# A change to a kernel

A Trainium2 kernel in Tile. Each change is traced through the code before it is run; then its result is given, and at the end why.

## The inputs

From the reference program:

~~~python
D_MODEL = 1024
BATCH = 1
SEQ = 128
DEPTH = 1
DEC_BATCH = 1
DEC_SEQ = 1024
PAST_LEN = 128
GRID_W = 64
POOL_GROUPS = 4
POOL_GROUP_WIDTH = 128
POOL_WIDTH = POOL_GROUPS * POOL_GROUP_WIDTH
POOL_WINDOWS = (2, 4, 8, 16)
LRU_WIDTH = D_MODEL
LRU_HEADS = 16
LRU_HEAD_DIM = LRU_WIDTH // LRU_HEADS
CONV_WIDTH = 4
CONV_LEFT = 2
LRU_C = 8.0
N_EXPERTS = 16
EXPERT_FF = 2048
CAPACITY_FACTOR = 2
N_MOD = 6
IN_WIDTH = POOL_WIDTH + LRU_WIDTH + 2 * D_MODEL
EPS = 1e-6
kernel_name = 'hybrid_pool_rglru_ecmoe_diffusion_step'
_drawn_inputs = setup_inputs
def setup_inputs(seed: int = 0) -> dict:
    key = jax.random.key(seed)
    ks = jax.random.split(key, 32)
    f32 = jnp.float32
    D, P, R, H, Dh, E, F = D_MODEL, POOL_WIDTH, LRU_WIDTH, LRU_HEADS, LRU_HEAD_DIM, N_EXPERTS, EXPERT_FF
    def nrm(k, shape, s):
        return jax.random.normal(k, shape, f32) * s
    a0 = jax.random.uniform(ks[19], (DEPTH, 2, R), f32, 0.9, 0.999)
    return {
        'x_prompt': nrm(ks[0], (BATCH, SEQ, D), 1.0),
        'x_sample': nrm(ks[1], (DEC_BATCH, DEC_SEQ, D), 1.0),
        'state_lru': nrm(ks[2], (DEC_BATCH, DEPTH, 2, R), 0.5),
        'c': nrm(ks[3], (DEC_BATCH, D), 1.0),
        'c_ctx': nrm(ks[4], (D,), 1.0),
        'norm1_g': 1.0 + nrm(ks[5], (DEPTH, D), 0.02),
        'norm2_g': 1.0 + nrm(ks[6], (DEPTH, D), 0.02),
        'final_g': 1.0 + nrm(ks[7], (D,), 0.02),
        'w_mod': nrm(ks[8], (DEPTH, D, N_MOD * D), 0.5 * D ** -0.5),
        'b_mod': nrm(ks[9], (DEPTH, N_MOD * D), 0.02),
        'w_in': nrm(ks[10], (DEPTH, D, IN_WIDTH), D ** -0.5),
        'pool_w': nrm(ks[11], (DEPTH, POOL_GROUPS, POOL_GROUP_WIDTH, POOL_GROUP_WIDTH), POOL_GROUP_WIDTH ** -0.5),
        'pool_scale': 1.0 + nrm(ks[12], (DEPTH, P), 0.02),
        'conv_w': nrm(ks[13], (DEPTH, CONV_WIDTH, R), CONV_WIDTH ** -0.5),
        'conv_b': nrm(ks[14], (DEPTH, R), 0.02),
        'lru_wr': nrm(ks[15], (DEPTH, 2, H, Dh, Dh), Dh ** -0.5),
        'lru_br': nrm(ks[16], (DEPTH, 2, R), 0.02),
        'lru_wi': nrm(ks[17], (DEPTH, 2, H, Dh, Dh), Dh ** -0.5),
        'lru_bi': nrm(ks[18], (DEPTH, 2, R), 0.02),
        'lru_lambda': jnp.log(a0) - jnp.log1p(-a0),
        'w_br_pool': nrm(ks[20], (DEPTH, P, D), P ** -0.5),
        'w_br_lru': nrm(ks[21], (DEPTH, R, D), R ** -0.5),
        'w_out': nrm(ks[22], (DEPTH, D, D), D ** -0.5),
        'router_w': nrm(ks[23], (DEPTH, D, E), D ** -0.5),
        'exp_w1': nrm(ks[24], (DEPTH, E, D, F), D ** -0.5),
        'exp_w3': nrm(ks[25], (DEPTH, E, D, F), D ** -0.5),
        'exp_w2': nrm(ks[26], (DEPTH, E, F, D), F ** -0.5),
    }
def setup_inputs(seed=0):
    import zlib
    import numpy as np
    out = dict(_drawn_inputs(seed))
    spreads = {}
    factors = {'state_lru': 6.698,
     'norm1_g': 3.91,
     'norm2_g': 8.0,
     'final_g': 7.812,
     'pool_scale': 8.0,
     'lru_br': 8.0,
     'lru_bi': 7.358,
     'conv_b': 3.486}
    for name, (base, spread) in spreads.items():
        noise = np.random.default_rng([zlib.crc32(name.encode()), seed]).standard_normal(out[name].shape)
        drawn = base * np.exp(spread * noise) if base else spread * noise
        out[name] = jnp.asarray(drawn.astype(out[name].dtype))
    for name, factor in factors.items():
        out[name] = (out[name] * factor).astype(out[name].dtype)
    return out
~~~

## The kernel

This version passes the check below. Parts that the changes do not touch are left out, as marked.

~~~python
from contextlib import ExitStack
import concourse.bass as bass
import concourse.tile as tile
from concourse import mybir
from concourse._compat import with_exitstack
from concourse.masks import make_identity
F32 = mybir.dt.float32
F32R = mybir.dt.float32r
BF16 = mybir.dt.bfloat16
I32 = mybir.dt.int32
U32 = mybir.dt.uint32
AF = mybir.ActivationFunctionType
OP = mybir.AluOpType
# ... lines 14 to 16 left out
P = 128
D = 1024
KD = D // P
SP = 128
SL = 1024
T = SP + SL
NT = T // P
CH = 384
NCH = T // CH
PW = 512
KP = PW // P
E = 16
FF = 2048
KF = FF // P
CAP = 128
PCAP = 16
S = CAP + PCAP
EPS = 1e-6
LW = 1161
LT = 1158
# ... lines 37 to 40 left out
def hybrid_step_kernel(ctx: ExitStack, tc: tile.TileContext, x_prompt, x_sample, state_lru, c, c_ctx,
# ... lines 42 to 45 left out
    V, A, G, PE, SY = nc.vector, nc.scalar, nc.gpsimd, nc.tensor, nc.sync
    def x_rows(i):
        return x_prompt[0] if i == 0 else x_sample[0, (i - 1) * P:i * P, :]
    const = ctx.enter_context(tc.tile_pool(name="const", bufs=1))
    dram = ctx.enter_context(tc.tile_pool(name="dram", bufs=1, space=DRAM))
    tpp = ctx.enter_context(tc.tile_pool(name="tpp", bufs=2, space=PSUM))
    ctx.enter_context(tc.manual_schedule())
    def tp_tile():
        return tpp.tile([P, 512], F32, name="tp")
    yh_d = dram.tile([KD, P, T], F32R, name="yh_d")
    yl_d = dram.tile([KD, P, T], F32R, name="yl_d")
    m_d = dram.tile([KD, P, T], F32, name="m_d")
    g2_d = dram.tile([KD, P, T], F32, name="g2_d")
    rows_d = dram.tile([8, D], F32, name="rows_d")
# ... lines 60 to 67 stand in the diff
    par_a = ini.tile([P, P], F32, name="par_a")
    par_b = ini.tile([P, P], F32, name="par_b")
    def flat(ap, n):
        return bass.AP(tensor=ap.tensor, offset=ap.offset, ap=[[P, n], [1, P]])
    IA, ofs = {}, 0
    for nm, ap, n in (("c", c, 8), ("ctx", c_ctx, 8), ("n1", norm1_g, 8), ("n2", norm2_g, 8),
                                     ("cw", conv_w, 32), ("cb", conv_b, 8), ("br", lru_br, 16),
                                     ("bi", lru_bi, 16), ("lam", lru_lambda, 16)):
        IA[nm] = ofs
        A.dma_start(par_a[ofs:ofs + n], flat(ap, n))
        ofs += n
    n_a = ofs
    IB, ofs = {}, 0
    for nm, ap, n in (("state", state_lru, 16), ("bm", b_mod, 48), ("ps", pool_scale, 4)):
        IB[nm] = ofs
        A.dma_start(par_b[ofs:ofs + n], flat(ap, n))
        ofs += n
    n_b = ofs
    ident = const.tile([P, P], F32, name="ident")
# ... lines 87 to 114 stand in the diff
    l_a = ini.tile([P, 16], F32, name="l_a")
    l_e = ini.tile([P, 16], F32, name="l_e")
    l_z = ini.tile([P, 16], F32, name="l_z")
    l_q = ini.tile([P, 16], F32, name="l_q")
    def softplus():
        A.activation(l_a, lamc, AF.Abs)
        A.activation(l_e, l_a, AF.Exp, scale=-1.0)
        V.tensor_scalar(l_z, l_e, 2.0, None, op0=OP.add)
        V.reciprocal(l_z, l_z)
        V.tensor_tensor(l_z, l_e, l_z, op=OP.mult)
        V.tensor_tensor(l_q, l_z, l_z, op=OP.mult)
# ... lines 126 to 129 left out
        V.tensor_tensor(l_a, l_a, l_z, op=OP.mult)
        V.tensor_scalar(l_e, lamc, -1.0, 0.0, op0=OP.mult, op1=OP.max)
        V.scalar_tensor_tensor(l_a, l_a, 2.0, l_e, op0=OP.mult, op1=OP.add)
        V.tensor_scalar(pk, l_a, 8.0, None, op0=OP.mult)
# ... lines 134 to 147 left out
    modc = const.tile([P, 3, 2, 16], F32, name="modc")
    s1 = const.tile([P, 2, KD], F32, name="s1")
    modcol = const.tile([P, 8, KD], F32, name="modcol")
    st_c = const.tile([P, 2, KD], F32, name="st_c")
    ss1 = const.tile([P, NT], F32, name="ss1")
    ss2 = const.tile([P, NT], F32, name="ss2")
    ss3 = const.tile([P, NT], F32, name="ss3")
    rs1, go1 = rms(ss1, "a", NT)
# ... lines 156 to 159 left out
    def acc_tile():
        return acc.tile([P, 3, 512], F32, name="a3")
    def split(raw):
        hi = wp.tile([P, 1024], F32R, name="hi")
        lo = wp.tile([P, 1024], F32R, name="lo")
        sh = list(raw.shape[1:])
        h, l = hi, lo
        if len(sh) == 2:
            h = hi[:, :sh[0] * sh[1]].rearrange("p (a b) -> p a b", a=sh[0])
            l = lo[:, :sh[0] * sh[1]].rearrange("p (a b) -> p a b", a=sh[0])
        A.copy(h, raw)
# ... lines 171 to 177 stand in the diff
        PE.matmul(out, wlo, xhi, start=False, stop=last)
    hn_hi = big.tile([P, KD, T], F32R, name="hn_hi", tag="H1")
    hn_lo = big.tile([P, KD, T], F32R, name="hn_lo", tag="H2")
    wm = w_mod[0]
    pmod = ExitStack()
    mrp = pmod.enter_context(tc.tile_pool(name="mrp", bufs=1, side="right"))
    def mod_cols(g, a0, na, mrow):
        t = tp_tile()
        for a in range(na):
            PE.transpose(t[:, 4 * a:4 * a + 4], mrow[:, a * P:(a + 1) * P], ident[:4, :4])
        tv = t[:, :4 * na].rearrange("p (a r) -> p a r", r=4)
        bm = col_b[:, IB["bm"] + g * 16 + a0:IB["bm"] + g * 16 + a0 + na]
        mtmp = mrp.tile([P, na, 2], F32, name="mtmp", bufs=2)
        V.tensor_tensor(mtmp, tv[:, :, 0:2], bm[:, :, None].to_broadcast([P, na, 2]), op=OP.add)
        V.tensor_tensor(modc[:, g, :, a0:a0 + na].rearrange("p z a -> p a z"), tv[:, :, 2:4], mtmp, op=OP.add)
# ... lines 193 to 239 stand in the diff
            dense_chunk(a3, w, kt, xh, xl, ch)
        return a3
    p0 = ExitStack()
    xsp = p0.enter_context(tc.tile_pool(name="xsp", bufs=1))
    xs = xsp.tile([P, NT, D], F32, name="xs")
    junk = xsp.tile([P, D], F32, name="junk")
    wraw = []
    def load_wm(q):
        r = xsp.tile([P, 1024], F32, name="wraw", bufs=7)
        SY.dma_start(r, wm[(q // 2) * P:(q // 2 + 1) * P, (q % 2) * 1024:(q % 2 + 1) * 1024])
        wraw.append(r)
    def load_x(i):
        SY.dma_start(xs[:, i, :], x_rows(i))
# ... lines 253 to 293 stand in the diff
        if n % 2:
            V.tensor_copy(mrow[:, n * 512:(n + 1) * 512], src)
        else:
            A.copy(mrow[:, n * 512:(n + 1) * 512], src)
    mod_cols(0, 0, 16, mrow)
# ... lines 299 to 319 stand in the diff
    spl.pop(("v", 0))
    spl.pop(("v", 1))
    softplus()
# ... lines 323 to 329 stand in the diff
    for a, b in ((0, 2), (LL, LL + 2), (1156, LW)):
        G.memset(vpad[:, a:b], 0.0)
    graw = lp.tile([P, 4, P], F32, name="graw")
    G.memset(graw, 0.0)
    LR = {}
# ... lines 335 to 341 stand in the diff
        A.copy(vpad[:, 132:132 + 256], a3[:, 0, SP:CH])
        A.copy(vpad[:, 388:388 + 768].rearrange("p (a b) -> p a b", a=2), a3[:, 1:3, :CH])
    def conv(j):
        vc = lp.tile([P, LT], F32, name="vc", bufs=2)
        V.tensor_scalar(vc, vpad[:, 2:2 + LT], ca("cw", 16 + j), ca("cb", j), op0=OP.mult, op1=OP.add)
        for k, o in ((0, 0), (1, 1), (3, 3)):
            V.scalar_tensor_tensor(vc, vpad[:, o:o + LT], ca("cw", 8 * k + j), vc, op0=OP.mult, op1=OP.add)
        vhi = lp.tile([P, LT], F32R, name="vhi")
        vlo = lp.tile([P, LT], F32R, name="vlo")
        V.tensor_copy(vhi, vc)
        G.tensor_tensor(vlo, vc, vhi.bitcast(F32), op=OP.subtract)
        ghi = lp.tile([P, 4, P], F32R, name="ghi")
        glo = lp.tile([P, 4, P], F32R, name="glo")
        V.tensor_copy(ghi, graw)
        V.tensor_tensor(glo, graw, ghi.bitcast(F32), op=OP.subtract)
        if j + 1 < KD:
            load_gates(j + 1)
        LR[j] = (vc, vhi, vlo, ghi, glo)
    def gates(j):
        vc, vhi, vlo, ghi, glo = LR[j]
        gt = []
        for m in range(4):
            a3 = acc_tile()
# ... lines 365 to 371 stand in the diff
        tt = []
        for z in range(2):
            t = lp.tile([P, LT], F32, name="lt", bufs=2)
            A.activation(t, gt[z], AF.Tanh, scale=pk[:, 8 * z + j:8 * z + j + 1])
# ... lines 376 to 389 stand in the diff
                o, aa, uu = (t[:, a:b] for t in (tt[z], gt[z], gt[2 + z]))
                if z:
                    o, aa, uu = o[:, ::-1], aa[:, ::-1], uu[:, ::-1]
                V.tensor_tensor_scan(o, aa, uu, init, op0=OP.mult, op1=OP.add)
# ... lines 394 to 400 stand in the diff
            V.tensor_copy(yh[:, o:o + n], tt[0][:, a:b])
            G.tensor_tensor(yl[:, o:o + n], tt[0][:, a:b], yh[:, o:o + n].bitcast(F32), op=OP.subtract)
        G.dma_start(yh_d[j], yh)
        G.dma_start(yl_d[j], yl)
    ppk = ExitStack()
    pdp = ExitStack()
    pyh = ExitStack()
    PADL = 16 * 80
# ... lines 409 to 419 stand in the diff
        pool_sb["icp"] = icp = pp.tile([P, 4, P], F32, name="icp")
        for g, w in enumerate(WINDOWS):
            for t, n in ((icl, GW), (icp, P)):
                G.memset(t[:, g, :], 1.0 / w)
                for q in range(w // 2):
                    G.memset(t[:, g, q:q + 1], 1.0 / (q + w // 2))
                for q in range(n - w // 2 + 1, n):
                    G.memset(t[:, g, q:q + 1], 1.0 / (n - q + w // 2))
        pwr = pp.tile([P, 4, P], F32, name="pwr", tag="ph")
        G.dma_start(pwr, pool_w[0].rearrange("g c d -> c g d"))
        pool_sb["pwh"] = pwh = pp.tile([P, 4, P], F32R, name="pwh")
        pool_sb["pwl"] = pwl = pp.tile([P, 4, P], F32R, name="pwl")
        V.tensor_copy(pwh, pwr)
        V.tensor_tensor(pwl, pwr, pwh.bitcast(F32), op=OP.subtract)
    def pool_evac(g, a3):
        pp, ppad = pool_sb["pool"], pool_sb["pad"]
# ... lines 436 to 442 left out
        bufs = [pp.tile([P, PADT], F32, name=f"pw{i}") for i in range(2)]
# ... lines 444 to 453 left out
        V.tensor_tensor(pll, cl, icb, op=OP.mult)
        V.tensor_tensor(pll, pll, lat, op=OP.subtract)
# ... lines 456 to 458 left out
        plo = pp.tile([P, T], F32R, name="plo")
        V.tensor_copy(ph, pl)
        V.tensor_tensor(plo, pl, ph.bitcast(F32), op=OP.subtract)
        pool_sb[g] = (pl, ph, plo)
    def pool_mm(g):
        pl, ph, plo = pool_sb[g]
        a3 = acc_tile()
        for ch in range(NCH):
            cs = slice(ch * CH, (ch + 1) * CH)
            mm3(a3[:, ch, :CH], pool_sb["pwh"][:, g, :], pool_sb["pwl"][:, g, :], ph[:, cs], plo[:, cs], True, True)
# ... lines 469 to 485 stand in the diff
            V.scalar_tensor_tensor(modcol[:, 2 + z, :], modc[:, 2, z, :8], 1.0, col_a[:, IA["n2"]:IA["n2"] + KD],
                                   op0=OP.add, op1=OP.mult)
            V.tensor_copy(modcol[:, 4 + z, :], modc[:, 1, z, 8:])
            V.tensor_copy(modcol[:, 6 + z, :], modc[:, 2, z, 8:])
        t = tp_tile()
        PE.transpose(t[:64, :P], modcol.rearrange("p a b -> p (a b)"), ident)
        mr = mrp.tile([64, P], F32, name="mr", bufs=1)
        A.copy(mr, t[:64, :P])
        SY.dma_start(rows_d.rearrange("r (j q) -> (r j) q", q=P), mr)
    def gate_evac(a3):
        g = sgp.tile([P, T], F32, name="sg")
        A.activation(g.rearrange("p (a b) -> p a b", a=3), a3[:, :, :CH], AF.Sigmoid)
# ... lines 498 to 508 stand in the diff
            v_evac(va[1])
# ... lines 510 to 522 stand in the diff
                cs = slice(ch * CH, (ch + 1) * CH)
                G.dma_start(y_lo[:, :, cs], yl_d[:, :, cs].rearrange("k p t -> p k t"))
# ... lines 525 to 533 stand in the diff
            a3 = dense(w, KP, pool_sb["yh"], pool_sb["yl"])
        elif kind == "bl":
            a3 = acc_tile()
            hi, lo = w
            for ch in range(NCH):
                cs = slice(ch * CH, (ch + 1) * CH)
                for k in range(KD):
                    PE.matmul(a3[:, ch, :CH], hi[:, k, :], y_hi[:, k, cs], start=k == 0, stop=False)
                    PE.matmul(a3[:, ch, :CH], lo[:, k, :], y_hi[:, k, cs], start=False, stop=False)
            for ch in range(NCH):
                cs = slice(ch * CH, (ch + 1) * CH)
                for k in range(KD):
                    PE.matmul(a3[:, ch, :CH], hi[:, k, :], y_lo[:, k, cs], start=False, stop=k == KD - 1)
        else:
            a3 = dense(w, KD, hn_hi, hn_lo)
        for f in late:
            f()
        late = []
# ... lines 552 to 565 stand in the diff
                y_hi = yhp.tile([P, KD, T], F32R, name="y_hi")
                for k in range(KD):
                    G.dma_start(y_hi[:, k, :], yh_d[k])
        elif kind == "g2":
            A.dma_start(g2_d[j], gate_evac(a3))
            gates(j)
        elif kind == "bp":
            gv = g1s[j].rearrange("p (a b) -> p a b", a=3)
            V.tensor_tensor(gv, gv, a3[:, :, :CH], op=OP.mult)
            G.dma_start(m_d[j], g1s.pop(j))
# ... lines 576 to 592 left out
    wop = pyh.enter_context(tc.tile_pool(name="wop", bufs=1, reuse_waits="tile"))
# ... lines 594 to 601 left out
    for k in range(KD):
        for h in range(2):
            hs = slice(h * 512, (h + 1) * 512)
            A.copy(wo_hi[:, k, hs], wos[k][:, hs])
            (G if k % 4 == 3 else V).tensor_tensor(wo_lo[:, k, hs], wos[k][:, hs], wo_hi[:, k, hs].bitcast(F32),
                                                   op=OP.subtract)
        if k + 4 < KD:
            wos.append(raw_tile())
            SY.dma_start(wos[k + 4], w_out[0, (k + 4) * P:(k + 5) * P, :])
    pmod.close()
    wstk.close()
# ... lines 613 to 619 stand in the diff
        return bass.AP(tensor=rows_d.tensor, offset=rows_d.offset + r * D, ap=[[0, P], [1, D]])
    rw = tk.tile([P, KD, E], F32, name="rw", bufs=1)
    SY.dma_start(rw, router_w[0].rearrange("(k p) e -> p k e", p=P))
    g1r = [tk.tile([P, D], F32, name=f"g1r{z}", bufs=1) for z in range(2)]
    mrows = {}
    def load_mrows(z):
        mrows[z] = (tk.tile([P, D], F32, name="s2r", bufs=1), tk.tile([P, D], F32, name="t2r", bufs=1))
        SY.dma_start(mrows[z][0], row(2 + z))
        SY.dma_start(mrows[z][1], row(4 + z))
    for z in range(2):
# ... lines 630 to 632 left out
    def project(i, h):
        z = 1 if i else 0
        hs = slice(h * 512, (h + 1) * 512)
# ... lines 636 to 646 left out
        PE.matmul(out, xhi, whi, start=first, stop=False)
        PE.matmul(out, xlo, whi, start=False, stop=False)
        PE.matmul(out, xhi, wlo, start=False, stop=last)
    hns = {}
    def norm2(i):
        z = 1 if i else 0
        x2 = x2s[i]
        hn = tk.tile([P, D], F32, name="hn", bufs=2)
        A.activation(hn, x2, AF.Square, accum_out=ss2[:, i:i + 1])
        go2(slice(i, i + 1))
        V.scalar_tensor_tensor(hn, x2, rs2[:, i:i + 1], mrows[z][0], op0=OP.mult, op1=OP.mult)
        V.tensor_tensor(hn, hn, mrows[z][1], op=OP.add)
# ... lines 659 to 686 left out
    for i, h in steps:
        project(i, h)
        if h == 1:
            if done:
                router(done.pop())
            norm2(i)
            done.append(i)
    router(done.pop())
    ptk.close()
    pw.close()
    pyh.close()
    pdp.close()
# ... lines 699 to 705 stand in the diff
    V.tensor_reduce(mx, lg, axis=AX.X, op=OP.add)
    V.reciprocal(mx, mx)
    V.tensor_tensor(lg, lg, mx[:, :, None].to_broadcast([P, NT, E]), op=OP.mult)
    for g in range(3):
        t = tp_tile()
# ... lines 711 to 722 stand in the diff
            V.max(val[:, s], a)
# ... lines 724 to 735 stand in the diff
        es = slice(8 * g, 8 * g + 8)
        A.dma_start(pgv[:, g:g + 1], pval[es])
        A.dma_start(pgf[:, g:g + 1], pixf[es])
    choose(aff[:, SP:], lval, lidx, CAP)
    V.tensor_copy(lixf, lidx)
    t = tp_tile()
    PE.transpose(t[:, :E], lval, ident[:E, :E])
    PE.transpose(t[:, E:2 * E], lixf, ident[:E, :E])
    V.tensor_copy(lgi, t[:, E:2 * E])
# ... lines 745 to 756 stand in the diff
            for w in (exp_w1, exp_w3):
                for kh in range(2):
                    chunks.append(w[0, e, kh * 512:(kh + 1) * 512, fb * 512:(fb + 1) * 512])
        for db in range(2):
# ... lines 761 to 767 stand in the diff
            r = ep.tile([P, 4, 512], F32, name="raw", bufs=RB)
            SY.dma_start(r, chunks[n].rearrange("(k p) f -> p k f", p=P))
            raw[n] = r
    def split_chunk(n):
        if n >= NC:
            return
        r = raw.pop(n)
        hi = ep.tile([P, 4, 512], F32R, name="hi", bufs=HB)
        lo = ep.tile([P, 4, 512], BF16, name="lo", bufs=HB)
        A.copy(hi, r)
# ... lines 778 to 781 left out
    def x_fetch(src, idx, tag="xg"):
        xg = ep.tile([P, D], F32, name="xg", tag=tag, bufs=2 if tag == "rows" else 1)
        G.indirect_dma_start(out=xg, out_offset=None, in_=src,
                             in_offset=bass.IndirectOffsetOnAxis(ap=idx, axis=0))
        return xg
    def to_cols(xg, dst):
        for h in range(2):
            t = tp_tile()
            for k in range(4):
                PE.transpose(t[:, k * P:(k + 1) * P], xg[:, (4 * h + k) * P:(4 * h + k + 1) * P], ident)
            A.copy(dst[:, 4 * h:4 * h + 4, :], t.rearrange("p (a b) -> p a b", a=4))
    xps = {}
# ... lines 794 to 808 stand in the diff
        return x2, xb
    iot = ep.tile([P, P], F32, name="iot")
    G.iota(iot, pattern=[[1, P]], base=0, channel_multiplier=0, allow_small_or_imprecise_dtypes=True)
    yps = {}
    def products(wt, x2, xb, j, a, q, k0, first, last):
        o = a[:, q, :2 * S]
        js = slice(j * P, (j + 1) * P)
        nw = 4 * len(wt)
        for k in range(nw):
            PE.matmul(o, wt[k // 4][0][:, k % 4, js], x2[:, k0 + k, :], start=first and k == 0, stop=False)
# ... lines 819 to 821 left out
    def sums(a, dst):
        b = ep.tile([P, 2, S], F32, name="bs", bufs=3)
        A.copy(b, a[:, :, S:2 * S])
        V.tensor_tensor(dst, a[:, :, :S], b, op=OP.add)
    def acc_pair():
        return acc3.tile([P, 2, 512], F32, name="ac")
    def finish(e, ot):
        rows = ep.tile([P, D], F32, name="rows", bufs=2)
        for h in range(2):
# ... lines 831 to 837 stand in the diff
        if e % 8 == 7:
            g = e // 8
# ... lines 840 to 852 stand in the diff
    for n in range(RB):
        load_chunk(n)
    nxt = [0]
    def ahead(n):
# ... lines 857 to 863 stand in the diff
    prev = None
    for e in range(E):
        x2, xb = X.pop(e)
        hh = ep.tile([P, KF, 2 * S], F32R, name="hh")
        hb = ep.tile([P, KF, S], BF16, name="hb")
        if e + 1 < E:
            fetched = x_fetch(hn_d[:, :], lgn[:, e + 1:e + 2])
        for fb in range(4):
            hs = []
            for w in range(2):
# ... lines 874 to 882 left out
                base += 2
                if w == 0:
                    A.activation(h, h, AF.Silu)
                if prev is not None and fb == 0 and w == 0:
                    finish(*prev)
                    prev = None
            h1, h3 = hs
            fs = slice(4 * fb, 4 * fb + 4)
            V.tensor_tensor(h1, h1, h3, op=OP.mult)
# ... lines 892 to 899 stand in the diff
        for db in range(2):
            aa = [acc_pair() for _ in range(2)]
            for half in range(2):
                wt = [hl[base], hl[base + 1]]
                for q in range(4):
                    products(wt, hh, hb, q, aa[q // 2], q % 2, 8 * half, half == 0, half == 1)
                    if q % 2 == 1:
                        ahead(base + 5 + q // 2)
                        if half == 1:
# ... lines 909 to 914 stand in the diff
    finish(*prev)
    fg = ep.tile([P, D], F32, name="fg", tag="xg", bufs=1)
    A.dma_start(fg, bass.AP(tensor=final_g.tensor, offset=final_g.offset, ap=[[0, P], [1, D]]))
    for i in range(NT):
        if i == 0:
            x3 = x2p
        else:
            x3 = ep.tile([P, 4, 512], F32, name="raw", bufs=RB).rearrange("p a b -> p (a b)")[:, :D]
            SY.dma_start(x3, x3_d[(i - 1) * P:i * P, :])
        o = ep.tile([P, D], F32, name="rows", bufs=2)
        A.activation(o, x3, AF.Square, accum_out=ss3[:, i:i + 1])
# ... lines 926 to 933 left out
def kernel(**inputs):
# ... lines 935 to 941 left out
    for name in _INS:
        a = _np.ascontiguousarray(inputs[name])
        arrays[f"in_{name}_dram"] = a
        args.append(nc.dram_tensor(f"in_{name}_dram", a.shape, _mybir.dt.from_np(a.dtype), kind="ExternalInput").ap())
    for i, (shape, dtype) in enumerate(_OUTS):
        dt = _mybir.dt.from_np(_np.dtype(dtype))
        args.append(nc.dram_tensor(f"out_{i}_dram", shape, dt, kind="ExternalOutput").ap())
# ... lines 949 to 952 left out
~~~

## The check

Each version is built for the chip and then run in the instruction-level simulator with its race detector on. The run must end, and the outputs must be finite and agree with the reference within bounds. A version can fail by a data race, a semaphore race, a deadlock, NaN or inf, wrong values, a read of memory that it has not written, or a refusal by the build. The simulator fills memory that was never written with NaN and refuses most reads of bytes that still belong to an earlier tile. Tile gives a tile its slot at its first write; tiles of one tag take their slots in the order in which the code first writes them, while other ready work may be reordered; a deadlock over slots is found when the kernel is built.

## Change 1, to the kernel above

~~~diff
--- before.py
+++ after.py
@@ -60,8 +60,9 @@
     hn_d = dram.tile([T, D], F32, name="hn_d")
     x3_d = dram.tile([SL, D], F32, name="x3_d")
     wstk = ExitStack()
-    wp = wstk.enter_context(tc.tile_pool(name="wp", bufs=3, side="right"))
+    wp = wstk.enter_context(tc.tile_pool(name="wp", bufs=4, side="right"))
     p1 = ExitStack()
+    cnp = p1.enter_context(tc.tile_pool(name="cnp", bufs=1))
     big = p1.enter_context(tc.tile_pool(name="big", bufs=1))
     pst = ExitStack()
     ini = pst.enter_context(tc.tile_pool(name="ini", bufs=1))
@@ -87,28 +88,10 @@
     make_identity(nc, ident)
     col_a = const.tile([P, P], F32, name="col_a")
     col_b = const.tile([P, P], F32, name="col_b")
-    tpa = tp_tile()
-    PE.transpose(tpa[:, :n_a], par_a[:n_a], ident[:n_a, :n_a])
-    A.copy(col_a[:, :n_a], tpa[:, :n_a])
-    tpb = tp_tile()
-    PE.transpose(tpb[:, :n_b], par_b[:n_b], ident[:n_b, :n_b])
-    V.tensor_copy(col_b[:, :n_b], tpb[:, :n_b])
     def ca(nm, j):
         return col_a[:, IA[nm] + j:IA[nm] + j + 1]
     def cb(nm, j):
         return col_b[:, IB[nm] + j:IB[nm] + j + 1]
-    sil = const.tile([P, 2, KD], F32, name="sil")
-    A.activation(sil[:, 0, :], col_a[:, IA["ctx"]:IA["ctx"] + KD], AF.Silu)
-    A.activation(sil[:, 1, :], col_a[:, IA["c"]:IA["c"] + KD], AF.Silu)
-    zer = ini.tile([P, P], F32, name="zer")
-    G.memset(zer, 0.0)
-    cond = const.tile([P, KD, P], F32R, name="cond")
-    for k in range(KD):
-        V.tensor_copy(cond[:, k, :], zer)
-    for z in range(2):
-        V.tensor_copy(cond[:, :, z], sil[:, z, :])
-    for z in range(2):
-        V.tensor_tensor(cond[:, :, 2 + z], sil[:, z, :], cond[:, :, z].bitcast(F32), op=OP.subtract)
     lamc = col_a[:, IA["lam"]:IA["lam"] + 16]
     nk = const.tile([P, 16], F32, name="nk")
     pk = const.tile([P, 16], F32, name="pk")
@@ -171,7 +154,7 @@
         V.tensor_tensor(l, raw, h.bitcast(F32), op=OP.subtract)
         return h, l
     def raw_tile():
-        return wp.tile([P, 1024], F32, name="raw", bufs=4)
+        return wp.tile([P, 1024], F32, name="raw", bufs=3)
     def mm3(out, whi, wlo, xhi, xlo, first, last):
         PE.matmul(out, whi, xhi, start=first, stop=False)
         PE.matmul(out, whi, xlo, start=False, stop=False)
@@ -193,47 +176,49 @@
     seq = []
     for j in range(8):
         seq += [("v", j), ("g2", j)]
-    seq += [("g1", 0)] + [("p", j) for j in range(4)] + [("g1", 1), ("bp", 0), ("bp", 1)]
+    seq += [("g1", 0), ("p", 0), ("g1", 1), ("p", 1), ("p", 2), ("p", 3), ("bp", 0), ("bp", 1)]
     for j in range(2, 8):
         seq += [("g1", j), ("bp", j)]
-    seq += [("bl", j) for j in range(8)]
-    full = []
-    n = 0
-    for jb in seq:
-        if jb[0] != "v" and jb[0] != "g2" and n < 16:
+    full = [("v", 0), ("v", 1), ("g2", 0), ("g2", 1)]
+    for n, jb in enumerate(seq[4:]):
+        full.append(jb)
+        if n < 32:
             full.append(("m", n))
-            n += 1
-        full.append(jb)
-    seq = [("v", 0), ("v", 1), ("g2", 0), ("g2", 1)] + full[4:]
+    seq = full + [("bl", j) for j in range(8)]
     first = {"v": 512, "p": 0, "g1": 1536, "g2": 2560, "bp": 0, "bl": 0}
     need = []
     for i, (kind, j) in enumerate(seq):
         if kind == "m":
-            for h in range(2):
-                need.append((i, wm[h * 512:(h + 1) * 512, 2048 + j * 256:2048 + (j + 1) * 256], 4, 256, h))
+            q, h = divmod(j, 2)
+            need.append((i, wm[h * 512:(h + 1) * 512, 2048 + q * 256:2048 + (q + 1) * 256], 4, 256))
         else:
             w = w_br_pool[0] if kind == "bp" else w_br_lru[0] if kind == "bl" else w_in[0]
             c0 = first[kind] + j * P
-            need.append((i, w[:, c0:c0 + P], KP if kind == "bp" else KD, P, 0))
+            need.append((i, w[:, c0:c0 + P], KP if kind == "bp" else KD, P))
     raws, spl = {}, {}
     issued = [0]
     def issue(n):
         while issued[0] < min(n, len(need)):
-            i, w, kt, nc_, h = need[issued[0]]
+            i, w, kt, nc_ = need[issued[0]]
             v = raw_tile()[:, :kt * nc_].rearrange("p (k f) -> p k f", k=kt)
             SY.dma_start(v, w.rearrange("(k p) f -> p k f", p=P))
-            raws[i, h] = v
+            raws[i] = v
             issued[0] += 1
-    def do_split(i):
-        if seq[i][0] == "m":
-            spl[seq[i]] = [split(raws.pop((i, h))) for h in range(2)]
-        else:
-            spl[seq[i]] = split(raws.pop((i, 0)))
-    def dense_chunk(a3, w, kt, xh, xl, ch):
+    done_split = [0]
+    def do_split(n):
+        while done_split[0] < min(n, len(seq)):
+            i = done_split[0]
+            issue(i + 1)
+            spl[seq[i]] = split(raws.pop(i))
+            done_split[0] += 1
+            issue(i + 3)
+    def dense_chunk(a3, w, kt, xh, xl, ch, hook=None):
         hi, lo = w
         cs = slice(ch * CH, (ch + 1) * CH)
         for k in range(kt):
             mm3(a3[:, ch, :CH], hi[:, k, :], lo[:, k, :], xh[:, k, cs], xl[:, k, cs], k == 0, k == kt - 1)
+            if hook is not None:
+                hook(k)
     def dense(w, kt, xh, xl):
         a3 = acc_tile()
         for ch in range(NCH):
@@ -253,41 +238,70 @@
     for q in range(7):
         load_wm(q)
     mp = [acc_tile(), acc_tile()]
+    wsp = [split(wraw[q]) for q in range(2)]
+    tpa = tp_tile()
+    PE.transpose(tpa[:, :n_a], par_a[:n_a], ident[:n_a, :n_a])
+    A.copy(col_a[:, :n_a], tpa[:, :n_a])
+    tpb = tp_tile()
+    PE.transpose(tpb[:, :n_b], par_b[:n_b], ident[:n_b, :n_b])
+    V.tensor_copy(col_b[:, :n_b], tpb[:, :n_b])
+    sil = cnp.tile([P, 2, KD], F32, name="sil")
+    A.activation(sil[:, 0, :], col_a[:, IA["ctx"]:IA["ctx"] + KD], AF.Silu)
+    A.activation(sil[:, 1, :], col_a[:, IA["c"]:IA["c"] + KD], AF.Silu)
+    zer = ini.tile([P, P], F32, name="zer")
+    G.memset(zer, 0.0)
+    cond = cnp.tile([P, KD, P], F32R, name="cond")
+    for k in range(KD):
+        V.tensor_copy(cond[:, k, :], zer)
+    for z in range(2):
+        V.tensor_copy(cond[:, :, z], sil[:, z, :])
+    for z in range(2):
+        V.tensor_tensor(cond[:, :, 2 + z], sil[:, z, :], cond[:, :, z].bitcast(F32), op=OP.subtract)
+    def sq1(g):
+        for i in range(3 * g, 3 * g + 3):
+            A.activation(junk, xs[:, i, :], AF.Square, accum_out=ss1[:, i:i + 1])
+    def norm1(g):
+        go1(slice(3 * g, 3 * g + 3))
+        for i in range(3 * g, 3 * g + 3):
+            V.tensor_scalar(xs[:, i, :], xs[:, i, :], rs1[:, i:i + 1], None, op0=OP.mult)
     for q in range(2 * KD):
         k, h = divmod(q, 2)
-        hi, lo = split(wraw[q])
+        hi, lo = wsp[q] if q < 2 else split(wraw[q])
         if q + 7 < 2 * KD:
             load_wm(q + 7)
+        if q == 1:
+            for i in range(3):
+                load_x(i)
+        if q == 10:
+            sq1(0)
+        if q == 13:
+            norm1(0)
         for n in range(2):
             ch = 2 * h + n
             o = mp[ch // 3][:, ch % 3, :]
             PE.matmul(o, cond[:, k, :], hi[:, n * 512:(n + 1) * 512], start=k == 0, stop=False)
             PE.matmul(o, cond[:, k, :], lo[:, n * 512:(n + 1) * 512], start=False, stop=k == KD - 1)
         if q == 9:
-            for i in range(3):
-                load_x(i)
             issue(2)
             for i in range(3, NT):
                 load_x(i)
-    def norm1(g):
-        gs = slice(3 * g, 3 * g + 3)
-        for i in range(3 * g, 3 * g + 3):
-            A.activation(junk, xs[:, i, :], AF.Square, accum_out=ss1[:, i:i + 1])
-        go1(gs)
-        for i in range(3 * g, 3 * g + 3):
-            V.tensor_scalar(xs[:, i, :], xs[:, i, :], rs1[:, i:i + 1], None, op0=OP.mult)
-    def hn_chunk(ch):
+    def hn_cols(ch, k):
         cs = slice(ch * CH, (ch + 1) * CH)
-        for k in range(KD):
-            t = tp_tile()
-            for q in range(3):
-                PE.transpose(t[:, q * P:(q + 1) * P], xs[:, 3 * ch + q, k * P:(k + 1) * P], ident)
-            f = xsp.tile([P, CH], F32, name="hf", bufs=3)
-            for a, b, z in ([(0, SP, 0), (SP, CH, 1)] if ch == 0 else [(0, CH, 1)]):
-                sc, bi = s1[:, z, k:k + 1], modc[:, 0, z, k:k + 1]
-                A.activation(hn_hi[:, k, ch * CH + a:ch * CH + b], t[:, a:b], AF.Identity, bias=bi, scale=sc)
+        t = tp_tile()
+        for q in range(3):
+            PE.transpose(t[:, q * P:(q + 1) * P], xs[:, 3 * ch + q, k * P:(k + 1) * P], ident)
+        f = xsp.tile([P, CH], F32, name="hf", bufs=2)
+        for a, b, z in ([(0, SP, 0), (SP, CH, 1)] if ch == 0 else [(0, CH, 1)]):
+            sc, bi = s1[:, z, k:k + 1], modc[:, 0, z, k:k + 1]
+            if k % 3:
+                A.activation(f[:, a:b], t[:, a:b], AF.Identity, bias=bi, scale=sc)
+            else:
                 V.tensor_scalar(f[:, a:b], t[:, a:b], sc, bi, op0=OP.mult, op1=OP.add)
-            (G if k % 3 == 2 else V).tensor_tensor(hn_lo[:, k, cs], f, hn_hi[:, k, cs].bitcast(F32), op=OP.subtract)
+        if k % 3:
+            V.tensor_copy(hn_hi[:, k, cs], f)
+        else:
+            A.copy(hn_hi[:, k, cs], f)
+        (G if k % 3 == 2 else V).tensor_tensor(hn_lo[:, k, cs], f, hn_hi[:, k, cs].bitcast(F32), op=OP.subtract)
     mrow = xsp.tile([4, 2048], F32, name="mrow")
     for n in range(4):
         src = mp[n // 3][:4, n % 3, :]
@@ -299,21 +313,26 @@
     for z in range(2):
         V.scalar_tensor_tensor(s1[:, z, :], modc[:, 0, z, 8:], 1.0, col_a[:, IA["n1"]:IA["n1"] + KD],
                                op0=OP.add, op1=OP.mult)
-    norm1(0)
-    do_split(0)
-    do_split(1)
-    hn_chunk(0)
-    norm1(1)
+    do_split(2)
+    for k in range(KD):
+        hn_cols(0, k)
+        if k == 2:
+            sq1(1)
+        if k == 5:
+            norm1(1)
     va = [acc_tile(), acc_tile()]
-    def dense_v(j, ch):
-        dense_chunk(va[j], spl["v", j], KD, hn_hi, hn_lo, ch)
-    dense_v(0, 0)
-    hn_chunk(1)
-    norm1(2)
+    def dense_v(j, ch, hook=None):
+        dense_chunk(va[j], spl["v", j], KD, hn_hi, hn_lo, ch, hook)
+    def hook1(k):
+        hn_cols(1, k)
+        if k == 2:
+            sq1(2)
+        if k == 5:
+            norm1(2)
+    dense_v(0, 0, hook1)
     dense_v(1, 0)
-    dense_v(0, 1)
-    hn_chunk(2)
-    issue(5)
+    dense_v(0, 1, lambda k: hn_cols(2, k))
+    do_split(4)
     dense_v(1, 1)
     dense_v(0, 2)
     dense_v(1, 2)
@@ -323,7 +342,7 @@
     p0.close()
     pst.close()
     psg = ExitStack()
-    sgp = psg.enter_context(tc.tile_pool(name="sgp", bufs=3))
+    sgp = psg.enter_context(tc.tile_pool(name="sgp", bufs=2))
     lw = ExitStack()
     lp = lw.enter_context(tc.tile_pool(name="lp", bufs=1))
     vpad = lp.tile([P, LW], F32, name="vpad")
@@ -335,7 +354,7 @@
     def load_gates(j):
         for m, w in enumerate((lru_wr, lru_wi)):
             for h in range(2):
-                G.dma_start(graw[h * 64:(h + 1) * 64, 2 * m:2 * m + 2, h * 64:(h + 1) * 64],
+                SY.dma_start(graw[h * 64:(h + 1) * 64, 2 * m:2 * m + 2, h * 64:(h + 1) * 64],
                              w[0, :, 2 * j + h].rearrange("z d e -> d z e"))
     def v_evac(a3):
         A.copy(vpad[:, 2:2 + SP], a3[:, 0, :SP])
@@ -365,7 +384,7 @@
             for ch in range(3):
                 cs = slice(ch * 386, (ch + 1) * 386)
                 mm3(a3[:, ch, :386], ghi[:, m, :], glo[:, m, :], vhi[:, cs], vlo[:, cs], True, True)
-            r = lp.tile([P, LT], F32, name="gate", bufs=4)
+            r = lp.tile([P, LT], F32, name="gate", bufs=5)
             A.activation(r.rearrange("p (a b) -> p a b", a=3), a3[:, :, :386], AF.Sigmoid,
                          bias=ca("br" if m < 2 else "bi", 8 * (m % 2) + j))
             gt.append(r)
@@ -376,14 +395,17 @@
             tt.append(t)
         for z in range(2):
             A.activation(gt[z], gt[z], AF.Exp, scale=nk[:, 8 * z + j:8 * z + j + 1])
+            q = lp.tile([P, LT], F32, name="lq", bufs=1)
+            A.activation(q, gt[z], AF.Square)
+            V.scalar_tensor_tensor(tt[z], q, 1.0, tt[z], op0=OP.add, op1=OP.mult)
+        for z in range(2):
             G.tensor_tensor(gt[2 + z], gt[2 + z], vc, op=OP.mult)
-        for z in range(2):
-            q = lp.tile([P, LT], F32, name="lq", bufs=1)
-            G.tensor_tensor(q, gt[z], gt[z], op=OP.mult)
-            V.scalar_tensor_tensor(tt[z], q, 1.0, tt[z], op0=OP.add, op1=OP.mult)
         for z in range(2):
             A.activation(tt[z], tt[z], AF.Sqrt)
             V.tensor_tensor(gt[2 + z], gt[2 + z], tt[z], op=OP.mult)
+        LR[j] = (gt, tt)
+    def scans(j):
+        gt, tt = LR.pop(j)
         for z in range(2):
             for n, (a, b) in enumerate(((0, SP), (LL, LL + SL))):
                 init = 0.0 if n == 0 else cb("state", 8 * z + j)
@@ -394,7 +416,7 @@
         V.tensor_copy(st_c[:, 0, j:j + 1], tt[0][:, SP - 1:SP])
         V.tensor_copy(st_c[:, 1, j:j + 1], tt[1][:, 0:1])
         yh = lp.tile([P, T], F32R, name="yh", tag="lq", bufs=1)
-        yl = lp.tile([P, T], F32R, name="yl", tag="gate", bufs=4)
+        yl = lp.tile([P, T], F32R, name="yl", tag="gate", bufs=5)
         for a, b, o in ((0, SP, 0), (LL, LL + SL, SP)):
             n = b - a
             V.tensor_tensor(tt[0][:, a:b], tt[0][:, a:b], tt[1][:, a:b], op=OP.add)
@@ -409,11 +431,11 @@
     PADT = PADL + 144
     pool_sb = {}
     def pool_setup():
-        dp = pdp.enter_context(tc.tile_pool(name="dp", bufs=1))
+        dp = pdp.enter_context(tc.tile_pool(name="dp", bufs=1, reuse_waits="tile"))
         pool_sb["dp"] = dp
         yp = dp.tile([P, 2, KP, T], F32R, name="yp", tag="D")
         pool_sb["yh"], pool_sb["yl"] = yp[:, 0], yp[:, 1]
-        pp = pool_sb["pool"] = ppk.enter_context(tc.tile_pool(name="pp", bufs=1))
+        pp = pool_sb["pool"] = ppk.enter_context(tc.tile_pool(name="pp", bufs=1, reuse_waits="tile"))
         pool_sb["pad"] = ppad = pp.tile([P, PADT], F32, name="ppad")
         G.memset(ppad, 0.0)
         pool_sb["icl"] = icl = pp.tile([P, 4, GW], F32, name="icl")
@@ -469,17 +491,18 @@
         A.activation(pl.rearrange("p (a b) -> p a b", a=3), a3[:, :, :CH], AF.Copy, scale=cb("ps", g))
         V.tensor_copy(pool_sb["yh"][:, g, :], pl)
         G.tensor_tensor(pool_sb["yl"][:, g, :], pl, pool_sb["yh"][:, g, :].bitcast(F32), op=OP.subtract)
-    def mod_block(q, w):
-        t = tp_tile()
-        for h in range(2):
-            hi, lo = w[h]
-            for k in range(4):
-                kk = 4 * h + k
-                PE.matmul(t[:, :256], cond[:, kk, :], hi[:, k, :], start=kk == 0, stop=False)
-                PE.matmul(t[:, :256], cond[:, kk, :], lo[:, k, :], start=False, stop=kk == KD - 1)
-        mrow = mrp.tile([4, 256], F32, name="mrow", bufs=2)
-        A.copy(mrow, t[:4, :256])
-        return lambda: mod_cols(1 + q // 8, 2 * (q % 8), 2, mrow)
+    mod_ps = {}
+    def mod_block(q, h, w):
+        t = mod_ps.setdefault(q, tp_tile() if h == 0 else None)
+        hi, lo = w
+        for k in range(4):
+            kk = 4 * h + k
+            PE.matmul(t[:, :256], cond[:, kk, :], hi[:, k, :], start=kk == 0, stop=False)
+            PE.matmul(t[:, :256], cond[:, kk, :], lo[:, k, :], start=False, stop=kk == KD - 1)
+        if h:
+            mrow = mrp.tile([4, 256], F32, name="mrow", bufs=2)
+            A.copy(mrow, t[:4, :256])
+            later.append([5, lambda: mod_cols(1 + q // 8, 2 * (q % 8), 2, mrow)])
     def mod_rows():
         for z in range(2):
             V.tensor_copy(modcol[:, z, :], modc[:, 1, z, :8])
@@ -498,11 +521,14 @@
         return g
     g1s = {}
     late = []
+    later = []
     load_gates(0)
     v_evac(va[0])
     for j in range(2):
-        do_split(2 + j)
+        do_split(5 + j)
         conv(j)
+        if j:
+            scans(0)
         a3 = dense(spl.pop(("g2", j)), KD, hn_hi, hn_lo)
         A.dma_start(g2_d[j], gate_evac(a3))
         if j == 0:
@@ -510,13 +536,12 @@
         gates(j)
     for i in range(4, len(seq)):
         kind, j = seq[i]
-        issue(sum(1 for q in need if q[0] <= i))
-        if i == 4:
-            do_split(i)
-        if i + 1 < len(seq):
-            issue(sum(1 for q in need if q[0] <= i + 1))
-            do_split(i + 1)
-        issue(sum(1 for q in need if q[0] <= i + 1) + 3)
+        do_split(i + 4)
+        for d in list(later):
+            d[0] -= 1
+            if d[0] <= 0:
+                d[1]()
+                later.remove(d)
         if kind == "bl" and j == 0:
             y_lo = big.tile([P, KD, T], F32R, name="y_lo", tag="H1")
             for ch in range(NCH):
@@ -525,9 +550,9 @@
             mg_hi = pool_sb["dp"].tile([P, KD, T], F32R, name="mg_hi", tag="D")
             mg_lo = big.tile([P, KD, T], F32R, name="mg_lo", tag="H2")
         if kind == "m":
-            late.append(mod_block(j, spl.pop((kind, j))))
-            if j == 15:
-                late.append(mod_rows)
+            mod_block(j // 2, j % 2, spl.pop((kind, j)))
+            if j == 31:
+                later.append([6, mod_rows])
             continue
         w = spl.pop((kind, j))
         if kind == "bp":
@@ -552,14 +577,16 @@
         if kind == "v":
             v_evac(a3)
             conv(j)
+            scans(j - 1)
         elif kind == "p":
-            if j == 0:
-                lw.close()
-                pool_setup()
             pool_evac(j, a3)
             late.append(lambda j=j: pool_mm(j))
         elif kind == "g1":
             g1s[j] = gate_evac(a3)
+            if j == 0:
+                scans(KD - 1)
+                lw.close()
+                pool_setup()
             if j == 3:
                 ppk.close()
                 yhp = pyh.enter_context(tc.tile_pool(name="yhp", bufs=1, reuse_waits="tile"))
@@ -613,7 +640,6 @@
     route = ctx.enter_context(tc.tile_pool(name="route", bufs=1, side="right"))
     x2p = route.tile([P, D], F32, name="x2p")
     lg = route.tile([P, NT, E], F32, name="lg")
-    aff = route.tile([E, T], F32, name="aff")
     ptk = ExitStack()
     tk = ptk.enter_context(tc.tile_pool(name="tk", bufs=2, side="right", reuse_waits="tile"))
     def row(r):
@@ -699,7 +725,16 @@
     psg.close()
     p1.close()
     sm = ctx.enter_context(tc.tile_pool(name="sm", bufs=1, side="right"))
-    mx = sm.tile([P, NT], F32, name="mx")
+    pgv = sm.tile([P, 2], F32, name="pgv")
+    pgf = sm.tile([P, 2], F32, name="pgf")
+    pgi = sm.tile([P, 2], I32, name="pgi")
+    lgv = sm.tile([P, E], F32, name="lgv")
+    lgi = sm.tile([P, E], I32, name="lgi")
+    lgn = sm.tile([P, E], I32, name="lgn")
+    pch = ExitStack()
+    chp = pch.enter_context(tc.tile_pool(name="chp", bufs=1, side="right"))
+    aff = chp.tile([E, T], F32, name="aff")
+    mx = chp.tile([P, NT], F32, name="mx")
     V.tensor_reduce(mx, lg, axis=AX.X, op=OP.max)
     V.tensor_tensor(lg, lg, mx[:, :, None].to_broadcast([P, NT, E]), op=OP.subtract)
     A.activation(lg, lg, AF.Exp)
@@ -711,12 +746,12 @@
         for q in range(3):
             PE.transpose(t[:E, q * P:(q + 1) * P], lg[:, 3 * g + q, :], ident)
         A.copy(aff[:, g * CH:(g + 1) * CH], t[:E, :CH])
-    pval = sm.tile([E, PCAP], F32, name="pval")
-    pidx = sm.tile([E, PCAP], U32, name="pidx")
-    pixf = sm.tile([E, PCAP], F32, name="pixf")
-    lval = sm.tile([E, CAP], F32, name="lval")
-    lidx = sm.tile([E, CAP], U32, name="lidx")
-    lixf = sm.tile([E, CAP], F32, name="lixf")
+    pval = chp.tile([E, PCAP], F32, name="pval")
+    pidx = chp.tile([E, PCAP], U32, name="pidx")
+    pixf = chp.tile([E, PCAP], F32, name="pixf")
+    lval = chp.tile([E, CAP], F32, name="lval")
+    lidx = chp.tile([E, CAP], U32, name="lidx")
+    lixf = chp.tile([E, CAP], F32, name="lixf")
     def choose(a, val, idx, n):
         for r in range(n // 8):
             s = slice(8 * r, 8 * r + 8)
@@ -724,12 +759,6 @@
             V.max_index(idx[:, s], val[:, s], a)
             if r + 1 < n // 8:
                 V.match_replace(a, val[:, s], a, -1.0)
-    pgv = sm.tile([P, 2], F32, name="pgv")
-    pgf = sm.tile([P, 2], F32, name="pgf")
-    pgi = sm.tile([P, 2], I32, name="pgi")
-    lgv = sm.tile([P, E], F32, name="lgv")
-    lgi = sm.tile([P, E], I32, name="lgi")
-    lgn = sm.tile([P, E], I32, name="lgn")
     choose(aff[:, :SP], pval, pidx, PCAP)
     V.tensor_copy(pixf, pidx)
     for g in range(2):
@@ -745,12 +774,12 @@
     V.tensor_scalar(lgn, t[:, E:2 * E], float(SP), None, op0=OP.add)
     V.tensor_copy(lgv, t[:, :E])
     V.tensor_copy(pgi, pgf)
+    pch.close()
     pe = ExitStack()
     ep = pe.enter_context(tc.tile_pool(name="ep", bufs=1, reuse_waits="tile"))
     acc3 = pe.enter_context(tc.tile_pool(name="acc3", bufs=3, space=PSUM))
-    g2r = [ep.tile([P, D], F32, name=f"g2r{z}") for z in range(2)]
-    for z in range(2):
-        A.dma_start(g2r[z], row(6 + z))
+    g2r = ep.tile([P, D], F32, name="g2r")
+    A.dma_start(g2r, row(7))
     chunks = []
     for e in range(E):
         for fb in range(4):
@@ -761,7 +790,7 @@
             for q in range(4):
                 chunks.append(exp_w2[0, e, q * 512:(q + 1) * 512, db * 512:(db + 1) * 512])
     NC = len(chunks)
-    RB, HB = 3, 6
+    RB, HB = 5, 6
     raw, hl = {}, {}
     def load_chunk(n):
         if n < NC:
@@ -794,15 +823,17 @@
     def x_cols(e, xg):
         if e % 8 == 0:
             pg = x_fetch(hn_d[:, :], pgi[:, e // 8:e // 8 + 1], "rows")
-            xp = ep.tile([P, KD, P], F32, name="xp")
+            xp = ep.tile([P, KD, P], F32, name="xp", tag="xp")
             to_cols(pg, xp)
             xps[e // 8] = xp
         xf = ep.tile([P, KD, S], F32, name="xf")
-        to_cols(xg, xf[:, :, :CAP])
         q = (e % 8) * PCAP
         G.tensor_copy(xf[:, :, CAP:], xps[e // 8][:, :, q:q + PCAP])
-        x2 = ep.tile([P, KD, 2 * S], F32R, name="x2", bufs=2)
-        xb = ep.tile([P, KD, S], BF16, name="xb", bufs=2)
+        to_cols(xg, xf[:, :, :CAP])
+        return xf
+    def x_parts(xf):
+        x2 = ep.tile([P, KD, 2 * S], F32R, name="x2")
+        xb = ep.tile([P, KD, S], BF16, name="xb")
         A.copy(x2[:, :, :S], xf)
         G.tensor_tensor(x2[:, :, S:], xf, x2[:, :, :S].bitcast(F32), op=OP.subtract)
         A.copy(xb, xf)
@@ -831,7 +862,7 @@
             t = tp_tile()
             for k in range(4):
                 PE.transpose(t[:, k * P:(k + 1) * P], ot[:, 4 * h + k, :CAP], ident)
-            V.scalar_tensor_tensor(rows[:, h * 512:(h + 1) * 512], t, lgv[:, e:e + 1], g2r[1][:, h * 512:(h + 1) * 512],
+            V.scalar_tensor_tensor(rows[:, h * 512:(h + 1) * 512], t, lgv[:, e:e + 1], g2r[:, h * 512:(h + 1) * 512],
                                    op0=OP.mult, op1=OP.mult)
         G.indirect_dma_start(out=x3_d[:, :], out_offset=bass.IndirectOffsetOnAxis(ap=lgi[:, e:e + 1], axis=0),
                              in_=rows, in_offset=None, compute_op=OP.add)
@@ -840,13 +871,15 @@
             oh = ep.tile([P, P], F32, name="oh")
             V.tensor_scalar(oh, iot, pgf[:, g:g + 1], None, op0=OP.is_equal)
             pr = ep.tile([P, D], F32, name="rows", bufs=2)
+            gc = ep.tile([P, D], F32, name="gc", tag="xp")
+            A.dma_start(gc, row(6))
             yp = yps[g]
             for h in range(2):
                 hs = slice(h * 512, (h + 1) * 512)
                 t = tp_tile()
                 for k in range(4):
                     PE.transpose(t[:, k * P:(k + 1) * P], yp[:, 4 * h + k, :], ident)
-                V.scalar_tensor_tensor(pr[:, hs], t, pgv[:, g:g + 1], g2r[0][:, hs], op0=OP.mult, op1=OP.mult)
+                V.scalar_tensor_tensor(pr[:, hs], t, pgv[:, g:g + 1], gc[:, hs], op0=OP.mult, op1=OP.mult)
                 t = tp_tile()
                 PE.matmul(t, oh, pr[:, hs], start=True, stop=True)
                 V.tensor_tensor(x2p[:, hs], x2p[:, hs], t, op=OP.add)
@@ -857,7 +890,7 @@
         while nxt[0] < min(n, NC):
             split_chunk(nxt[0])
             nxt[0] += 1
-    X = {0: x_cols(0, x_fetch(hn_d[:, :], lgn[:, 0:1]))}
+    X = {0: x_parts(x_cols(0, x_fetch(hn_d[:, :], lgn[:, 0:1])))}
     fetched = {}
     ahead(4)
     base = 0
@@ -892,8 +925,6 @@
             A.copy(hh[:, fs, :S], h1)
             V.tensor_tensor(hh[:, fs, S:], h1, hh[:, fs, :S].bitcast(F32), op=OP.subtract)
             G.tensor_copy(hb[:, fs], h1)
-            if fb == 2 and e + 1 < E:
-                X[e + 1] = x_cols(e + 1, fetched)
         ot = ep.tile([P, KD, S], F32, name="ot")
         if e % 8 == 0:
             yps[e // 8] = ep.tile([P, KD, P], F32, name="yps")
@@ -909,6 +940,11 @@
                             d = 4 * db + q - 1
                             sums(aa[q // 2], ot[:, d:d + 2])
                 base += 2
+                if db == 0 and e + 1 < E:
+                    if half == 0:
+                        xf = x_cols(e + 1, fetched)
+                    else:
+                        X[e + 1] = x_parts(xf)
         q = (e % 8) * PCAP
         G.tensor_copy(yps[e // 8][:, :, q:q + PCAP], ot[:, :, CAP:])
         prev = (e, ot)
~~~

### Trace

1. Hunks in diff order.
 - `wp` bufs 3→4; new pool `cnp` inside `p1`; `sil` and `cond` move to it, built after the first two `split` calls.
 - `raw_tile` bufs 4→3.
 - `seq` is rebuilt with 32 half "m" jobs; `need` holds one load per job; `do_split(n)` counts.
 - `hn_cols` replaces `hn_chunk`, and `sq1` is split from `norm1`; `hf` bufs 3→2; hooks run inside `dense_chunk`.
 - `sgp` 3→2; gate loads move to SY; tag `gate` 4→5; `scans(j)` is split from `gates(j)`.
 - `dp` and `pp` get `reuse_waits="tile"`; `pool_setup` runs at ("g1", 0).
 - `mod_block` handles a half; `later` delays `mod_cols` and `mod_rows`.
 - `aff`, `mx` and the chooser tiles move to `chp`, closed before `ep`.
 - `g2r` is one tile (row 7); RB 3→5; tag `xp` is shared with new `gc` (row 6); `x_cols` is cut in two; `x2` and `xb` drop to one slot; the call moves into the `db == 0` loop.

2. `seq` counts. The old-style list from index 4 has 12 v/g2 jobs, 8 from g1/p/bp, and 12 from the last g1/bp pairs: 32 entries, each followed by an "m" for n = 0..31. Then 8 "bl" follow. The total is 4 + 64 + 8 = 76. ("m", 31) is index 67, and `later.append([6, mod_rows])` fires at index 73, inside the loop. Its `mod_cols`, queued with 5, fires at 72, before it. The order holds.

3. Split slots, four `hi` and four `lo`. `do_split(4)` holds v0, v1, g2-0, g2-1. `do_split(5)` gives index 4 the slot of v0, whose last reads, `dense_v(0, 2)`, are already written. `do_split(6)` uses the slot of v1. At i = 4, `do_split(8)` splits 6 and 7 into the g2 slots, both read by then. At i = 5, index 8 takes the slot of index 4. At the last trips `min(n, len(seq))` bounds it. Four jobs are live at most, and this closes.

4. Raw slots, three. Inside `do_split`, `issue(i + 1)`, the split, then `issue(i + 3)` leaves i+1 and i+2 loaded. That fits. Does the `w_out` prologue break? The printed `wos[k + 4]` directly after an append implies four tiles are in the list before k = 0. The lines that load them are left out. A fourth load on SY would wait for `wos[0]`, whose readers are on A and V and do not depend on that load by any printed line. No cycle follows from it here.

5. `mod_block`. `tp_tile()` is called only at h = 0, and the `t` of q is held for two trips in one of two `tp` slots. `mrow` of q is written at trip i, and its `mod_cols` fires at i+5. The next `mrow` comes at i+4 and the one after at i+8, so two are live with bufs=2. `modc` groups 1 and 2 are complete before `mod_rows` reads them. `cond` lies in `cnp`, closed only at `p1.close()`. Closed.

6. LRU. `gates(j)` writes four `gate` tiles and two `lt`; `scans(j)` reads them and writes `yl` in the fifth `gate` slot. The order is conv(j+1), scans(j), gates(j+1): in the two-trip loop by `if j: scans(0)`, later by `scans(j - 1)`, and scans(7) at ("g1", 0) before `lw.close()`. `lq` is used by q for z = 0 and 1, then by `yh`, each after the last read of the one before. `vc` is read inside `gates` and has two slots. Closed.

7. `sgp` with two slots. g1-0 and g1-1 are live together; bp0 and bp1 pop them before g1-2; after that one pair at a time. The p jobs write no `sg`. Closed.

8. Norm. `sq1(0)` at q = 10 reads rows loaded at q = 1; `norm1(0)` at 13 precedes `hn_cols(0, k)`. `hook1` calls `hn_cols(1, k)` for all k before `dense_v(1, 0)` and `dense_v(0, 1)`; `norm1(1)` was called in the chunk 0 loop. Chunk 2 follows `norm1(2)` in the same manner. Closed.

9. Chooser. `pgv`, `pgf`, `lgv`, `lgi`, `lgn`, `pgi` stay in `sm`, and only intermediates die at `pch.close()`, after `V.tensor_copy(pgi, pgf)`. Space in the expert phase: RB adds 2 × 8192 = 16384 bytes; `x2` saves 8·288·4 = 9216, `xb` 8·144·2 = 2304, and `g2r` 4096. That is +768, while `cond` (4096) and `aff` (4608) leave long-lived pools. No space fault is indicated.

10. Expert inputs, with one slot each. `X[e + 1] = x_parts(xf)` comes after all `fb` products of expert e, the readers of `x2` and `xb`. `xf` is written at half 0 and read at half 1. `xg` for e+1 is fetched after `to_cols` of e. Closed.

11. Tag `xp`: the pool is opened with `bufs=1`, and neither tile passes its own count, so there is one slot. First writes in code order:
 - expert 0 preparation: `xp` of group 0, read through `x_cols(7)` (during e = 6);
 - e = 7, db = 0, half = 0: `x_cols(8)` takes `if e % 8 == 0` and writes `xp` of group 1. Group 0 is finished, so the slot passes on;
 - e = 8, fb = 0, w = 0: `finish(*prev)` with prev = (7, ot); 7 % 8 == 7, so `A.dma_start(gc, row(6))` is the third tile.
 When is group 1 released? `G.tensor_copy(xf[:, :, CAP:], xps[e // 8][:, :, q:q + PCAP])` reads `xps[1]` for e = 8..15, called in trips 7 to 14. The release comes after `x_cols(15)`, in trip 14. So `gc`, written in trip 8, waits for trip 14.

12. Can trip 14 be reached without `gc`? The operation `V.scalar_tensor_tensor(pr[:, hs], ..., gc[:, hs], ...)` on V needs `gc`. The Trainium skill says VectorE's queue is strict FIFO, so if it is issued in place, the later V work of trip 8, `V.tensor_tensor(h1, h1, h3, op=OP.mult)`, stops behind it.

13. Suppose a scheduler delays that V operation. `pr` has tag `rows`, and its first write is that operation. The `rows` tile of `finish(8)` comes after `pr` in the same tag, so it waits too. `finish(8)` is the reader of `ot` of expert 8, and `ot` has one slot; `ot` of expert 9 is first written by `sums` in trip 9, so it waits. Those `sums` release `acc3` tiles (three slots), so the later `acc_pair` tiles for trips 10 onward get none. Products of trips 10 to 13 cannot run. `x2` has one slot, so `x2` of the next experts waits for them, `xf` stays held, and `x_cols(15)` never writes its `xf`. The cycle is gc → release of xp(1) → x_cols(15) → acc and ot → rows → pr → gc. Reordering does not open it.

14. Was this wait absent before? Formerly row 6 sat in `g2r[0]`, loaded once, so `finish(7)` waited for nothing. For group 1, `finish(15)` runs after `x_cols(15)`, so only the group 0 use of `gc` is caught.

15. Ranking. The `xp`/`gc` slot cycle is certain on every order, and a deadlock over slots is found at build, ahead of any simulated value. The `wos` prologue under three raw slots is only possible and gives no shown cycle. The forecast is a deadlock, with `gc` in trip 8 waiting on `xp` of group 1.

Verdict before the run: it deadlocks (chance of passing: 4 in 100).

### Result

The version deadlocked.

~~~text
DeadlockException: Deadlock detected!
Tile gc_15565 (needed by I-15566, InstDMACopy from kernel.py::875) is waiting for a slot of tag 'xp' of pool 'ep' (bufs=1); all of that tag's slots are held by xp_15171.
Tile raw_15627 (needed by I-15628, InstDMACopy from kernel.py::798) is waiting for a slot of tag 'raw' (without tag= or offset=, a tile's tag is its name) of pool 'ep' (bufs=5); all of that tag's slots are held by raw_15365, raw_15404, raw_15446, raw_15500, raw_15543.
If the tiles on a line above must be live at the same time, raise bufs= for their tag or give some of them another tag.
  line 985, in kernel: with _tile.TileContext(nc) as tc:
~~~

## Trying a fix

Steps 11 to 13 found it: gc_15565 is the row 6 load in `finish(7)`, xp_15171 is group 1's `xp`, which `x_cols(15)` still has to read. The second line's raw_15627, with five raw tiles held, is likely the backlog behind it. `gc` needs its own slot.

~~~diff
--- before.py
+++ after.py
@@ -872,5 +872,5 @@
             V.tensor_scalar(oh, iot, pgf[:, g:g + 1], None, op0=OP.is_equal)
             pr = ep.tile([P, D], F32, name="rows", bufs=2)
-            gc = ep.tile([P, D], F32, name="gc", tag="xp")
+            gc = ep.tile([P, D], F32, name="gc")
             A.dma_start(gc, row(6))
             yp = yps[g]
~~~

With its own tag, `gc` is first written without waiting for `xp`, and its second use follows the reads of the first. The slot adds 4096 bytes to step 9's +768, 4864 in all; `cond` and `aff` alone free 8704, so space should fit. The remaining risk is a race or wrong value that the build deadlock hid, since no version of this change has been simulated. Chance of passing: 87 in 100.

The patched version read memory that it had not written, or went out of bounds.

~~~text
RuntimeError: Attempt to read data for sbuf tensor yp_3068 (id: 354) accessed memory that's potentially conflicting with
  - vc_2753 (line 364, id: 321)
~~~

### A second try, on top of the first

The first fault is gone: the version now builds, and a fault hidden by the deadlock shows. The message names a read of yp_3068 on bytes last tied to vc_2753, of the closed `lp`. `yp` is filled one group per `pool_mm`, queued in `late`. The new `seq` puts ("p", 3) at index 38, ("m", 17) at 39 and ("bp", 0) at 40. The "m" trip continues before `late` is run, and the "bp" trip runs it only after its `dense` over all four groups, so group 3 of `yh` and `yl` is unwritten. Formerly ("g1", 1) stood between and ran `pool_mm(3)`. A repair must run `late` before a "bp" product; doing so there keeps the new order of jobs. Only the p jobs append to `late`, so no other printed place needs it.

~~~diff
--- before.py
+++ after.py
@@ -557,4 +557,7 @@
         w = spl.pop((kind, j))
         if kind == "bp":
+            for f in late:
+                f()
+            late = []
             a3 = dense(w, KP, pool_sb["yh"], pool_sb["yl"])
         elif kind == "bl":
~~~

At index 40 `pool_mm(3)` now writes group 3 before `dense` reads it; for later bp jobs `late` is already empty, and the flush after the product finds nothing twice. Its accumulator is taken and evacuated before the product takes one, so no slot is held across, and no tile is added. What remains is a further fault in the norm, LRU or expert phases that simulation has not yet reached. Chance of passing: 86 in 100.

The patched version passed the check.

The runs confirm both faults: after the first patch the build no longer stopped, and after the second the check passed, though the patched version was not run on a chip. Both patches cure their faults. The first gives up 4096 bytes of the space saved, the second nothing of the new job order. Putting `("g1", 1)` between `("p", 3)` and `("bp", 0)` again would also mend the second, by the printed code.

## Why change 1 failed

Two rules decide the case. The message of the build gives the first: with one slot in a tag, a later tile waits until the tile that holds the slot is released. Before the change, row 6 had a tile of its own in `g2r`, so no `xp` stood in its way.

The second comes from the check: it refuses most reads of a tile's bytes that come before that tile has written them. A job queued in `late` runs in a later trip that does not `continue`, and there after the product. Before the change, a "g1" trip stood between the last "p" job and the first "bp" job, so `pool_mm(3)` had run before `yh` and `yl` were read.

On a chip. The build stops while the instructions are being ordered, so no program exists and nothing reaches a chip.

The trace in hindsight. Step 11 decided the first fault: one `xp` slot, third user `gc` in trip 8, release in trip 14. Steps 12 and 13 trace the stall through V, `rows`, `ot` and `acc3`; the message shows it at the DMA itself, with `raw` backed up, so 13 describes a delay that no run shows, and it leans on left-out product lines.

False in 13: "`finish(8)` is the reader of `ot`"; `G.tensor_copy(yps[e // 8][:, :, q:q + PCAP], ot[:, :, CAP:])` reads it too. False in 14: "`finish(7)` waited for nothing"; it still took `rows` and `tp_tile()` slots, but no `xp` slot. The counts of 76 jobs, indices 67, 72 and 73, and +768 bytes hold.

The `wos` doubt of step 4 rested on left-out lines; the patched version keeps three `raw_tile` slots and passes, which settles it for this check.

The trace missed the second fault, which the deadlock hid. Step 2 counted the rebuilt `seq` and checked the order of `later`, but did not ask which trip empties `late` now that "m" follows `("p", 3)` and `("bp", 0)` follows that.

To carry over. When a new tile is given the tag of a one-slot tile to save space, list that tag's first writes in code order and find the last read of the tile just before it; if that read comes later in the code's order than the new tile's first write, the slot frees only after that read, and the build deadlocks when the read in turn waits behind the new tile. When a job list is reordered, also check that each queued write still runs before its first reader.
